# A change to a kernel

A Trainium2 kernel in Tile. Each change is traced through the code before it is run; then its result is given, and at the end why.

## The inputs

From the reference program:

~~~python
D_MODEL = 1024
BATCH = 1
SEQ = 512
DEPTH = 2
GRID_W = 64
CTX_LEN = 256
EPS = 1e-6
LN_EPS = 64e-5
MIX_W = D_MODEL
CHUNK = 128
A_GROUPS = 4
A_WIDTH = MIX_W // 2
A_GDIM = A_WIDTH // A_GROUPS
B_HEAD = 64
B_WIDTH = MIX_W // 2
B_HEADS = B_WIDTH // B_HEAD
DECAY_LORA = 64
AAA_LORA = 64
GATE_LORA = 128
C_WIDTH = MIX_W
C_HEADS = 4
C_HEAD = C_WIDTH // C_HEADS
QKV_BLOCK = 4
C_CHUNK = 128
D_FF = 2816
N_EVEN = (DEPTH + 1) // 2
N_ODD = DEPTH // 2
AB_IN = 2 * A_WIDTH + 3 * B_WIDTH + 2 * DECAY_LORA + 2 * AAA_LORA + GATE_LORA
C_IN = 2 * C_WIDTH + 4 * C_HEADS
kernel_name = 'hybrid_gmlp_rwkv7_mlstm_dit_block'
_first_inputs = setup_inputs
_narrow_inputs = setup_inputs
~~~

The reference program's inputs, by name, type and shape:

~~~text
x: float32 [1, 512, 1024]
c: float32 [1, 1024]
ctx: float32 [1, 256, 1024]
c_ctx: float32 [1024]
ada_w: float32 [2, 1024, 6144]
ada_b: float32 [2, 6144]
norm_mix_pre: float32 [2, 1024]
norm_mix_post: float32 [2, 1024]
norm_ffn_pre: float32 [2, 1024]
norm_ffn_post: float32 [2, 1024]
ffn_up: float32 [2, 1024, 5632]
ffn_conv: float32 [2, 3, 3, 2816]
ffn_conv_b: float32 [2, 2816]
ffn_down: float32 [2, 2816, 1024]
ab_w_in: float32 [1, 1024, 2944]
ab_w_out: float32 [1, 1024, 1024]
a_ws: float32 [1, 4, 128, 128]
a_bs: float32 [1, 4, 128]
a_gv: float32 [1, 4, 128]
b_shift: float32 [1, 3, 1536]
b_w0: float32 [1, 2, 512]
b_w_up: float32 [1, 2, 64, 512]
b_a0: float32 [1, 2, 512]
b_a_up: float32 [1, 2, 64, 512]
b_g_up: float32 [1, 128, 512]
b_kk: float32 [1, 512]
b_ka: float32 [1, 512]
b_rk: float32 [1, 8, 64]
b_ln_g: float32 [1, 8, 64]
b_ln_b: float32 [1, 8, 64]
c_w_in: float32 [1, 1024, 2064]
c_w_out: float32 [1, 1024, 1024]
c_conv: float32 [1, 3, 1024]
c_conv_b: float32 [1, 1024]
c_wq: float32 [1, 256, 4, 4]
c_wk: float32 [1, 256, 4, 4]
c_wv: float32 [1, 256, 4, 4]
c_bi: float32 [1, 2, 4]
c_bf: float32 [1, 2, 4]
c_norm: float32 [1, 4, 256]
c_skip: float32 [1, 1024]
~~~

## The kernel

This version passes the check below. Parts that the changes do not touch are left out, as marked.

~~~python
import math
from contextlib import ExitStack, nullcontext
import numpy as np
import concourse.bass as bass
import concourse.tile as tile
from concourse import mybir
F32 = mybir.dt.float32
F32R = mybir.dt.float32r
AF = mybir.ActivationFunctionType
ALU = mybir.AluOpType
PSUM = bass.MemoryType.PSUM
DRAM = bass.MemoryType.DRAM
P = 128
D = 1024
KT = 8
T = 768
TC = 256
TL = 512
EPS = 1e-6
LN_EPS = 64e-5
NH = 22
EH = math.exp(-0.5)
class _Cols:
    def __init__(self):
        self.n = 0
        self.at = {}
    def add(self, name, k):
        self.at[name] = (self.n, k)
        self.n += k
PC = _Cols()
# ... lines 31 to 43 left out
PF = _Cols()
# ... lines 45 to 47 left out
PM = _Cols()
# ... lines 49 to 53 left out
CC = _Cols()
# ... lines 55 to 57 left out
def build(tc, *args, **kw):
    with ExitStack() as ctx:
        _build(ctx, tc, *args, **kw)
def _build(ctx, tc, xall, par, cst, ada_w, ada_t, w_in, w_out, ffn_up, ffn_down, lora, wsT, a_bs, c_in, c_gate, c_out, mneg, parf, parm, out):
    nc = tc.nc
    cp = ctx.enter_context(tc.tile_pool(name="const", bufs=1))
    dr = ctx.enter_context(tc.tile_pool(name="dram", bufs=1, space=DRAM))
    sm = ctx.enter_context(tc.tile_pool(name="small", bufs=1))
    pp = ctx.enter_context(tc.tile_pool(name="psum", bufs=1, space=PSUM))
    turn = {}
    def bank(name, role):
        turn[role] = turn.get(role, -1) + 1
        return pp.tile([P, 512], F32, tag=role[turn[role] % len(role)], name=name)
    par_s = cp.tile([P, PC.n], F32, name="par_s")
    nc.scalar.dma_start(par_s, par)
    cst_s = cp.tile([P, CC.n], F32, name="cst_s")
    nc.scalar.dma_start(cst_s, cst)
    def pc(name, i=0, n=1):
        o, k = PC.at[name]
        return par_s[:, o + i:o + i + n]
    def cc(name):
        o, k = CC.at[name]
        return cst_s[:, o:o + k]
    ident = cc("ident")
    eps_t = cp.tile([P, 4], F32, name="eps_t")
# ... lines 83 to 86 left out
        pool, rawp, raw, hi, lo = None, None, 2, 2, 2
        sub = nc.vector
    def load_raw(src, name, pool=None, w=1024):
        raw = (pool or strm.rawp).tile([P, 1024], F32, tag="raw", name=f"raw_{name}", bufs=strm.raw)[:, :w]
        nc.sync.dma_start(raw if len(src.shape) == 2 else raw.rearrange("p (a t) -> p a t", t=src.shape[-1]), src)
        return raw
    def load_w(src, name, pool=None, bufs=2, rawp=None, fine=False):
        raw = load_raw(src, name, rawp)
        pool, nh, nl = (pool, bufs, bufs) if pool else (strm.pool, strm.hi, strm.lo)
        hi = pool.tile([P, 1024], F32R, tag="hi", name=f"hi_{name}", bufs=nh)
        lo = pool.tile([P, 1024], F32R, tag="lo", name=f"lo_{name}", bufs=nl)
        for c in (slice(0, 1024),) if not fine else (slice(0, 512), slice(512, 1024)):
            nc.scalar.activation(hi[:, c], raw[:, c], AF.Copy)
            strm.sub.tensor_tensor(lo[:, c], raw[:, c], hi[:, c].bitcast(F32), ALU.subtract)
        return hi, lo
    def split(h, hi, lo):
        nc.vector.tensor_copy(hi, h)
        nc.vector.tensor_tensor(lo, h, hi.bitcast(F32), ALU.subtract)
    mm = nc.tensor.matmul
    V = nc.vector
    A = nc.scalar
    G = nc.gpsimd
    silu = cp.tile([P, KT, 32], F32, name="silu")
# ... lines 110 to 112 left out
    mod = [cp.tile([P, 2, 48], F32, name=f"mod{l}") for l in range(2)]
    def ada_gen(g, pool, tag, rawb, cols=1024, rtag="araw", width=None):
        n = min(2048, 5120 - g * 2048)
        m = n // 512
        pb = bank(f"ada_{g}", tag)
        for kt in range(KT):
            for c0 in range(0, n, cols):
                pl = pool[(c0 // cols) % len(pool)] if isinstance(pool, list) else pool
                raw = pl.tile([P, width or cols], F32, tag=rtag, name=f"ada{g}{kt}{c0}", bufs=rawb)[:, :cols]
# ... lines 122 to 128 left out
        sb = (pool[0] if isinstance(pool, list) else pool).tile([P, width or 512], F32, tag=rtag, name=f"adasb_{g}", bufs=rawb)[:, :512]
# ... lines 130 to 138 left out
    srow = dr.tile([16, P], F32, name="srow")
    def silu_rows(role):
        t = sm.tile([P, 2, KT], F32, tag="srt", name="srt")
        V.tensor_copy(t, silu[:, :, 0:2].rearrange("p k c -> p c k"))
        pt = bank("srp", role)
        nc.tensor.transpose(pt[0:16, 0:P], t.rearrange("p c k -> p (c k)"), ident)
        r = sm.tile([16, P], F32, tag="ggr", name="srr")
        V.tensor_copy(r, pt[0:16, 0:P])
        nc.scalar.dma_start(srow, r)
    def ada_sums(rows, place):
# ... lines 149 to 152 left out
        for i in range(56):
            l, c = divmod(i + 40, 48)
            o = PC.at[f"ada_b{l}"][0] + c
            acc = sm.tile([P, 2, 2], F32, tag="aac", name=f"aac{i}", bufs=3)
# ... lines 157 to 166 left out
    def scale_vec(l, which):
        t = cp.tile([P, 2, 8], F32, name=f"gsc{l}{which}")
        nm = ("mix_pre", "ffn_pre")[which] + str(l)
        mi = (1, 4)[which]
        for cnd in range(2):
            nc.vector.scalar_tensor_tensor(t[:, cnd, :], mod[l][:, cnd, mi * 8:mi * 8 + 8], 1.0,
                                           pc(nm, 0, 8), ALU.add, ALU.mult)
        gsc[(l, which)] = t
    def rstd_of(a, b, name):
        r = sm.tile([P, 1], F32, tag="rstd", name=f"rstd_{name}", bufs=6)
        G.tensor_scalar(r, a, b, EPS, ALU.add, ALU.add)
        G.tensor_tensor(r, r, eps_t[:, 2:3], ALU.pow)
        return r
    def rstd_from(ss, name, inv_n, np_=P):
        r = sm.tile([P, 1], F32, tag="rstd", name=f"rstd_{name}", bufs=6)
        nc.gpsimd.tensor_scalar(r, ss, inv_n, EPS, ALU.mult, ALU.add)
        nc.gpsimd.tensor_tensor(r, r, eps_t[:, 2:3], ALU.pow)
        return r
    def norm_T(l, which, xt, hT, pool, scaled, t0, nt, cnd, role):
# ... lines 186 to 189 left out
        for i in range(t0, t0 + nt):
            q = []
            for hf in range(2):
                q.append(sm.tile([P, 1], F32, tag="sq", name=f"sn_{l}{which}{i}{hf}", bufs=12))
                j = pool.tile([P, 512], F32, tag="cv", name=f"nj_{l}{which}{i}{hf}", bufs=3)
# ... lines 195 to 201 left out
        for kt in range(KT):
# ... lines 203 to 205 left out
            h = pool.tile([P, 512], F32, tag="hf", name=f"hf_{l}{which}{t0}{kt}", bufs=2)
# ... lines 207 to 209 left out
    def proj_pass(unit, hT, name, role, g):
        wh = unit[0].rearrange("p (k c) -> p k c", k=KT)
        wl = unit[1].rearrange("p (k c) -> p k c", k=KT)
        p = bank(f"{'pc' if g else 'pl'}_{name}", role)[:, :(TL, TC)[g]]
        hh, hl = hT[2 * g:2 * g + 2]
        for kt in range(KT):
            mm(p, wh[:, kt, :], hh[:, kt], start=(kt == 0), stop=False)
            mm(p, wh[:, kt, :], hl[:, kt], start=False, stop=False)
            mm(p, wl[:, kt, :], hh[:, kt], start=False, stop=(kt == KT - 1))
        return p
    def proj_cm(unit, hT, name, role, ctx_too=True):
        return proj_pass(unit, hT, name, role, 0), proj_pass(unit, hT, name, role, 1) if ctx_too else None
    def h_tiles(pool, name, ctx_too=True):
        return [(pool[tg] if isinstance(pool, dict) else pool).tile([P, KT, w], F32R, tag=f"{tg}_{hl}", name=f"{name}_{tg}{hl}")
                for tg, w in (("lat", TL), ("ctx", TC))[:2 if ctx_too else 1] for hl in ("hi", "lo")]
    def conv3(dst, src, w0, w1, w2, n, bias=None):
        if bias is None:
            nc.scalar.activation(dst, src, AF.Copy, scale=w1)
        else:
            nc.scalar.activation(dst, src, AF.Identity, scale=w1, bias=bias)
        nc.vector.scalar_tensor_tensor(dst[:, 1:n], src[:, 0:n - 1], w0, dst[:, 1:n], ALU.mult, ALU.add)
        nc.vector.scalar_tensor_tensor(dst[:, 0:n - 1], src[:, 1:n], w2, dst[:, 0:n - 1], ALU.mult, ALU.add)
    mixd = dr.tile([8, P, T], F32, name="mixd")
    def woven(*gens):
        live = [[g[0], 0, g[1], g[2] if len(g) > 2 else 0.0] for g in gens]
        while live:
            k = min(range(len(live)), key=lambda j: live[j][3] + (1 - live[j][3]) * (live[j][1] + 0.5) / live[j][2])
            try:
                next(live[k][0])
                live[k][1] += 1
            except StopIteration:
                live.pop(k)
            yield
    def weave(*gens):
        for _ in woven(*gens):
            pass
    def part_of(g, n):
        for _ in range(n):
            next(g)
            yield
    def run(gen):
        for _ in gen:
            pass
    grow = [dr.tile([4, D], F32, name=f"grow{l}") for l in range(2)]
    def gate_rows(l, which, role):
        gg = sm.tile([P, 2, 8], F32, tag="gg", name=f"gg{l}{which}")
        m = (2, 5)[which] * 8
        nm = ("mix_post", "ffn_post")[which] + str(l)
        for cnd in range(2):
            V.tensor_tensor(gg[:, cnd], mod[l][:, cnd, m:m + 8], pc(nm, 0, 8), ALU.mult)
        pt = bank(f"ggt{l}{which}", role)
        nc.tensor.transpose(pt[0:16, 0:P], gg.rearrange("p a b -> p (a b)"), ident)
        gr = sm.tile([16, P], F32, tag="ggr", name=f"ggr{l}{which}")
        V.tensor_copy(gr, pt[0:16, 0:P])
        nc.sync.dma_start(grow[l][which * 2:which * 2 + 2].rearrange("r (k p) -> (r k) p", p=P), gr)
    with ExitStack() as lx:
        keep = lx.enter_context(tc.tile_pool(name="keep0", bufs=1))
        sgd = keep.tile([P, T], F32, name="sgd")
        tx = ExitStack()
        wkT = tx.enter_context(tc.tile_pool(name="inv0", bufs=1, side="right"))
        rx = ExitStack()
        wkR = rx.enter_context(tc.tile_pool(name="strm0", bufs=1, side="right"))
        hx = ExitStack()
        hp = hx.enter_context(tc.tile_pool(name="hT0", bufs=1, side="right"))
        hT = h_tiles(hp, "h0")
        strm.pool, strm.rawp, strm.sub = wkR, wkR, nc.gpsimd
        with ExitStack() as nx:
            npool = nx.enter_context(tc.tile_pool(name="nrm0", bufs=1))
            xt = [npool.tile([P, D], F32, tag="xt", name=f"x0_{i}", bufs=6) for i in range(6)]
# ... lines 279 to 284 left out
            xT = npool.tile([P, KT, T], F32, name="xT0")
            for (t0, nt, c0) in ((2, 4, 0), (0, 2, TL)):
                dgs = []
                for i in range(t0, t0 + nt):
                    ss = sm.tile([P, 1], F32, tag="ss", name=f"ss_00{i}", bufs=6)
                    j = npool.tile([P, D], F32, tag="nj", name=f"nj_00{i}")
# ... lines 291 to 313 left out
        wkS = lx.enter_context(tc.tile_pool(name="set3", bufs=1))
        ex = ExitStack()
        wkP = ex.enter_context(tc.tile_pool(name="prep0", bufs=1, side="right"))
        lw = wkP.tile([P, 1024], F32, name="lw")
        nc.scalar.dma_start(lw, lora[:, 0:1024])
        wsT_s = wkR.tile([P, 512], F32, name="wsT_s")
        scm = wkP.tile([P, T], F32, name="scm")
        G.memset(scm, 1.0)
        G.memset(scm.rearrange("p (c t) -> p c t", t=64)[:, :, 0:1], 0.0)
        hw0 = wkP.tile([P, 16], F32, name="hw0")
        V.tensor_scalar(hw0[:, 0:8], pc("w0", 0, 8), 0.5, None, ALU.mult)
        V.tensor_scalar(hw0[:, 8:16], pc("a0", 0, 8), 0.5, None, ALU.mult)
        hka = wkP.tile([P, 8], F32, name="hka")
# ... lines 327 to 331 left out
        twd = wkP.tile([P, T], F32, name="twd")
        adt = wkP.tile([P, T], F32, name="adt")
        prbank = lambda name: bank(name, "2435")
        def unit(col, name):
            return proj_cm(load_w(w_in[col], f"win{col}"), hT, name, "01")
        def lora_in(i, dst, fn, sc):
            pl, pcx = lps[i] if i < 2 else unit(20 + i, f"lora{i}")
            A.activation(dst[:, 0:TC], pcx, fn, scale=sc)
            A.activation(dst[:, TC:T], pl, fn, scale=sc)
        def conv_tile(col, pool, tag, name, bufs=1):
            pl, pcx = unit(col, name)
            y = pool.tile([P, T], F32, tag=tag, name=name, bufs=bufs)
            ci = col - 8
            for (a, n, src) in ((0, TC, pcx), (TC, TL, pl)):
                conv3(y[:, a:a + n], src, pc("shift0", ci), pc("shift1", ci), pc("shift2", ci), n)
            return y
        def bcast_mm(lhsT, rhs, name, bk):
            pb = bk(f"{name}b")
            mm(pb[:, :TC], lhsT, rhs[:, 0:TC], start=True, stop=True)
            pa = bk(f"{name}a")
            mm(pa, lhsT, rhs[:, TC:T], start=True, stop=True)
            return ((slice(0, TC), pb[:, :TC]), (slice(TC, T), pa))
        def rev(ap, d):
            return ap[:, ::-1] if d else ap
        st = {}
        setd = [dr.tile([P, 9216], F32, name=f"setd{ct}") for ct in range(3)]
        SET = (("RB", 3072), ("LB", 3072), ("TT", 1536), ("vT", T), ("bv", T))
        def set_tiles(pool, ct):
            return {k: pool.tile([P, n], F32, tag=k, name=f"{k}{ct}", bufs=1) for k, n in SET}
        def set_part(ct, k):
            o = 0
            for kk_, n in SET:
                if kk_ == k:
                    return setd[ct][:, o:o + n]
                o += n
        c3 = lambda t: t.rearrange("p (c t) -> p c t", t=64)
        def prep_e(ct, kT, rT):
            s = st[ct]
            W = lambda tag, name: wkP.tile([P, T], F32, tag=tag, name=f"{name}{ct}", bufs=TMP if tag == "tmp" else 1)
# ... lines 371 to 385 left out
            for d in range(2):
                n = f"{ct}_{d}"
                r0 = 64 * d
                def up(wofs, src, nm):
                    w = lw[r0:r0 + 64, wofs + ct * 128:wofs + ct * 128 + 128]
                    pb = prbank(f"{nm}b{n}")
                    mm(pb[:, :TC], w, src[r0:r0 + 64, 0:TC], start=True, stop=True)
                    pa = prbank(f"{nm}a{n}")
                    mm(pa, w, src[r0:r0 + 64, TC:T], start=True, stop=True)
                    return pa, pb[:, :TC]
                sl_l, sl_c = (slice(TC, T), slice(0, TC)) if d == 0 else (slice(0, TL), slice(TL, T))
# ... lines 397 to 409 left out
                Pe = wkP.tile([P, 12, 65], F32, tag="Pe", name=f"Pe{n}", bufs=2)
# ... lines 411 to 415 left out
                yield
                rb, lb = RBv[:, d * 12:d * 12 + 12], LBv[:, d * 12:d * 12 + 12]
                V.tensor_tensor(rb[:, :, 0, :], c3(rev(kk, d)), Pe[:, :, 0:64], ALU.mult)
                bt = W("tmp", f"bt{d}_")
                V.scalar_tensor_tensor(bt, a, 1.0, rev(kkh, d), ALU.add, ALU.mult)
                A.activation(a, a, AF.Identity, scale=hka[:, ct:ct + 1], bias=hka[:, 4 + ct:5 + ct])
                V.tensor_tensor(lb[:, :, 0, :], c3(bt), c3(Pi), ALU.mult)
                yield
                V.tensor_tensor(rb[:, :, 1, :], c3(rev(rT, d)), Pe[:, :, 1:65], ALU.mult)
                V.tensor_tensor(a, a, rev(kT, d), ALU.mult)
                V.tensor_tensor(lb[:, :, 1, :], c3(a), c3(Pi), ALU.mult)
# ... lines 427 to 438 left out
        def prep_n(ct):
# ... lines 440 to 442 left out
            NF = wkT.tile([P, 2, 32, 32], F32, tag="NF", name=f"NF{ct}")
            G.memset(NF[:, 0, 24:32, :], 0.0)
            for g8 in range(3):
                px, py = bank(f"nx{ct}{g8}", "23"), bank(f"ny{ct}{g8}", "45")
                for k in range(8):
                    u = g8 * 8 + k
                    mm(px[0:64, k * 64:k * 64 + 64], LBv[0:64, u, 0, :], RBv[0:64, u, 0, :], start=True, stop=True)
                    mm(py[64:128, k * 64:k * 64 + 64], LBv[64:128, u, 0, :], RBv[64:128, u, 0, :], start=True, stop=True)
                us = slice(g8 * 8, g8 * 8 + 8)
                for (pp, b0, e) in ((px, 0, A), (py, 64, V)):
                    p3 = pp.rearrange("p (u t) -> p u t", t=64)
                    cpy = e.copy if e is A else e.tensor_copy
# ... lines 455 to 463 left out
        def prep_t(ct, prbank):
            s = st[ct]
            NF = s["NF"]
            Ai = wkT.tile([P, 32, 32], F32, tag="Ai", name=f"Ai{ct}")
            V.transpose(Ai, NF[:, 0].rearrange("p u t -> p t u"))
            On = wkT.tile([P, 24, 32], F32, tag="On", name=f"On{ct}")
            V.transpose(On, NF[:, 1, 0:24])
            Ti = wkT.tile([P, 32, 32], F32, tag="Ti", name=f"Ti{ct}")
            G.memset(Ti, 0.0)
            G.memset(Ti.rearrange("p a b -> p (a b)")[:, 0:1024:33], 1.0)
            for s_ in range(31):
                m = 31 - s_
                for e, tag, c0, c1 in ((V, "fs", 0, min(s_ + 1, SPLIT)), (G, "fg", SPLIT, s_ + 1)):
# ... lines 477 to 479 left out
                    tp = wkT.tile([P, 272 if tag == "fs" else FGN], F32, tag=tag, name=f"{tag}{ct}{s_}")
# ... lines 481 to 486 left out
            Td = wkT.tile([P, 32, 32], F32, tag="Ai", name=f"Td{ct}")
            Tn = wkT.tile([P, 32, 32], F32, tag="Tn", name=f"Tn{ct}")
            V.transpose(Td, Ti)
            V.transpose(Tn, Ti.rearrange("p t s -> p s t"))
            s["TT"] = wkS.tile([P, 1536], F32, tag="TT", name=f"TT{ct}")
            TT = c3(s["TT"])
# ... lines 493 to 498 left out
            Wm = wkT.tile([P, 24, 32], F32, tag="Ai", name=f"Wm{ct}")
            for (u0, nu) in ((0, 16), (16, 8)):
                for b0 in (0, 64):
                    pw = prbank(f"w{ct}{u0}{b0}")
                    for k in range(nu):
                        mm(pw[b0:b0 + 32, k * 32:k * 32 + 32], On[b0 + 32:b0 + 64, u0 + k, :],
                           TT[b0 + 32:b0 + 64, u0 + k, 32:64], start=True, stop=True)
                    A.copy(Wm[b0:b0 + 32, u0:u0 + nu, :], pw[b0:b0 + 32, 0:nu * 32].rearrange("p (u t) -> p u t", t=32))
                yield
            for (u0, nu) in ((0, 16), (16, 8)):
                for b0 in (0, 64):
                    pw = prbank(f"t{ct}{u0}{b0}")
                    for k in range(nu):
                        mm(pw[b0:b0 + 32, k * 32:k * 32 + 32], Tn[b0:b0 + 32, :, u0 + k],
                           Wm[b0:b0 + 32, u0 + k, :], start=True, stop=True)
                    V.tensor_copy(TT[b0:b0 + 32, u0:u0 + nu, 32:64],
                                  pw[b0:b0 + 32, 0:nu * 32].rearrange("p (u t) -> p u t", t=32))
# ... lines 516 to 518 left out
        crit = lambda n: tc.high_priority(offset=n) if n else nullcontext()
        hsl = (slice(0, 64), slice(64, 128))
        def prep_g(ct, g):
            s = st[ct]
            n = f"{ct}{g}"
            rb, lb = s["rb"][g], s["lb"][g]
            AZ = ch.tile([P, 2, 8, 128], F32, tag="AZ", name=f"AZ{n}", bufs=4)
            for d in range(2):
                xs = [bank(f"az{n}{d}{h}", "01") for h in range(2)]
                for j in range(4):
                    for h in range(2):
                        mm(xs[h][:, j * 128:j * 128 + 128], lb(d, j)[hsl[h]], rb(d, j)[hsl[h]], start=True, stop=True)
                for h in range(2):
                    V.tensor_tensor(AZ[:, h, 4 * d:4 * d + 4], xs[h].rearrange("p (u t) -> p u t", t=128),
                                    maskA.unsqueeze(1).to_broadcast([P, 4, 128]), ALU.mult)
                yield
            LT = ch.tile([P, 8, 128], F32, tag="LT", name=f"LT{n}", bufs=4)
            W = ch.tile([P, 8, 2, 64], F32, tag="W", name=f"W{n}", bufs=4)
            Q0 = ch.tile([P, 8, 64], F32, tag="Q0", name=f"Q0{n}", bufs=4)
            for d in range(2):
                x = bank(f"lt{n}{d}", "01")
                for j in range(4):
                    nc.tensor.transpose(x[:, j * 128:j * 128 + 128], lb(d, j), ident)
                A.copy(LT[:, 4 * d:4 * d + 4], x.rearrange("p (u t) -> p u t", t=128))
                x = bank(f"vt{n}{d}", "01")
                for j in range(4):
                    c = (4 * g + j + 8 * d) % 12 * 64
                    nc.tensor.transpose(x[:, j * 128:j * 128 + 128], s["vp"][d][:, c:c + 128], ident)
                A.copy(W[64:128, 4 * d:4 * d + 4], x[64:128].rearrange("p (u h t) -> p u h t", h=2, t=64))
                yield
            x = bank(f"q0{n}", "01")
            for k in range(8):
                for h in range(2):
                    mm(x[hsl[h], k * 64:k * 64 + 64], AZ[64:128, h, k, 0:64], W[64:128, k, h], start=True, stop=True)
            A.copy(Q0, x.rearrange("p (u t) -> p u t", t=64))
            s["g"][g] = AZ, LT, W, Q0
            yield
        def chains(cts, y2):
            dh = [(d, h) for d in range(2) for h in range(2)]
            S = [None, None]
            roles = ("23", "45")
            for i in range(12):
                g, j = divmod(i, 4)
                us = (i, 12 + (8 + i) % 12)
                cks = (i, 11 - (8 + i) % 12)
                lane = []
                for k, ct in enumerate(cts):
                    s = st[ct]
                    AZ, LT, W, Q0 = s["g"][g]
                    n = f"{ct}_{i}"
                    lane.append((k, s, n, AZ, LT, W, Q0, bank(f"c{n}", "24"[k]), bank(f"e{n}", "35"[k])))
                reg = lambda b, q: b[:, q * 128:q * 128 + 128].rearrange("p (d t) -> p d t", d=2)
                out = lambda b, q, d, h, r=None: b[hsl[h if r is None else r], q * 128 + d * 64:q * 128 + d * 64 + 64]
                w2 = lambda tag, k, n, bufs=1: ch.tile([P, 2, 64], F32, tag=f"{tag}{k}", name=f"{tag}{n}", bufs=bufs)
                qs, sp = [None, None], [None, None]
                for k, s, n, AZ, LT, W, Q0, pb, pe in lane:
                    with crit(CR):
                        if i:
                            for d, h in dh:
                                mm(out(pb, 0, d, h), s["rb"][g](d, j)[hsl[h], 0:64], S[k][hsl[h], d], start=True, stop=True)
                            qs[k] = w2("Qs", k, n)
                            V.tensor_tensor(qs[k], reg(pb, 0), Q0[:, j:8:4], ALU.add)
                        if 0 < i < 11:
                            sp[k] = w2("SP", k, n)
                            G.tensor_tensor(sp[k], S[k], s["PL"][:, us[0]:us[1] + 1:us[1] - us[0]].unsqueeze(2).to_broadcast([P, 2, 64]), ALU.mult)
                yield
                for k, s, n, AZ, LT, W, Q0, pb, pe in lane:
                    with crit(CR):
                        for d, h in dh:
                            mm(out((pb, pe)[h], 1, d, 0), s["tt"][g](d, j)[hsl[h]],
                               qs[k][hsl[h], d] if i else Q0[hsl[h], 4 * d + j], start=True, stop=True)
                        A.copy(W[0:64, j:8:4, 0], reg(pb, 1)[0:64])
                        V.tensor_copy(W[0:64, j:8:4, 1], reg(pe, 1)[0:64])
                yield
                Sn = [None, None]
                for k, s, n, AZ, LT, W, Q0, pb, pe in lane:
                    if i < 11:
                        with crit(CR):
                            for d, h in dh:
                                mm(out(pb, 2, d, h), LT[:, 4 * d + j, h * 64:h * 64 + 64], W[:, 4 * d + j, h], start=True, stop=True)
                            Sn[k] = w2("S", k, n, 2)
                            for d in range(2):
                                pl = s["PL"][:, us[d]:us[d] + 1]
                                if i:
                                    V.scalar_tensor_tensor(Sn[k][:, d], reg(pb, 2)[:, d], pl, sp[k][:, d], ALU.mult, ALU.add)
                                else:
                                    V.tensor_scalar(Sn[k][:, d], reg(pb, 2)[:, d], pl, None, ALU.mult)
                yield
                first = i < 2 or 4 <= i < 8
                lo, hi = min(cks), max(cks)
                for k, s, n, AZ, LT, W, Q0, pb, pe in lane:
                    py = bank(f"y{n}", "6")
                    for d in range(2):
                        rv = lambda ap: ap[:, ::-1] if d else ap
                        for h in range(2):
                            o = out(py, 0, int(cks[d] == hi), h)
                            mm(o, W[:, 4 * d + j, h], rv(AZ[:, h, 4 * d + j, 64:128]), start=True, stop=not i)
                            if i:
                                mm(o, S[k][hsl[h], d], rv(s["rb"][g](d, j)[hsl[h], 64:128]), start=False, stop=True)
                    yv = c3(y2[:, k])[:, lo:hi + 1:hi - lo]
                    if first:
                        A.copy(yv, reg(py, 0))
                    else:
                        V.tensor_tensor(yv, reg(py, 0), yv, ALU.add)
                S = Sn
                yield
        def finish(cts, y2, roles):
            cbank = [lambda name, r=r: bank(name, r) for r in roles]
            parts = (slice(0, TC), slice(TC, T))
            work = []
            for k, ct in enumerate(cts):
                y, yc = y2[:, k], late["p"].tile([P, T], F32, tag="ep", name=f"yc{ct}", bufs=2)
                work.append((ct, yc, y, cbank[k]))
                for sl, pb in bcast_mm(cc("Cen"), y, f"cen{ct}", cbank[k]):
                    V.tensor_copy(yc[:, sl], pb)
# ... lines 634 to 651 left out
        def sgu(g):
            role = "7" if g == 3 else "67"
            pl, pcx = unit(g, f"u{g}")
            ug = wkR.tile([P, T], F32, tag="ug", name=f"ug{g}", bufs=1)
# ... lines 656 to 659 left out
            vg = wkR.tile([P, T], F32, tag="vg", name=f"vg{g}", bufs=1)
            A.activation(vg[:, 0:TC], pcx, AF.Gelu_apprx_tanh)
            A.activation(vg[:, TC:T], pl, AF.Gelu_apprx_tanh)
            bsb = wkR.tile([P, P], F32, tag="bsb", name=f"bsb{g}")
            nc.sync.dma_start(bsb, a_bs[:, g * 128:g * 128 + 128].to_broadcast([P, P]))
            yield
            for (t0, nt) in ((0, 2), (2, 4)):
                pt = bank(f"vt{g}{t0}", role)
                for i in range(nt):
                    tk = t0 + i
                    nc.tensor.transpose(pt[:, i * 128:i * 128 + 128], vg[:, tk * 128:tk * 128 + 128], ident)
                vns = []
                for i in range(nt):
                    tk = t0 + i
                    ss = sm.tile([P, 1], F32, tag="ss", name=f"sgss{g}{tk}", bufs=6)
                    vn = wkR.tile([P, P], F32, tag="vn", name=f"vn{g}{tk}", bufs=5)
                    A.activation(vn, pt[:, i * 128:i * 128 + 128], AF.Square, accum_out=ss)
                    r = rstd_from(ss, f"sg{g}{tk}", 1.0 / 128)
                    V.tensor_scalar(vn, pt[:, i * 128:i * 128 + 128], r, None, ALU.mult)
                    vns.append(vn)
                pz = bank(f"pz{g}{t0}", role)
                for i in range(nt):
                    mm(pz[:, i * 128:i * 128 + 128], vns[i], wsT_s[:, g * 128:g * 128 + 128], start=True, stop=True)
                w = nt * 128
                o = vg[:, t0 * 128:t0 * 128 + w]
# ... lines 685 to 692 left out
        def ada_job(jobs, pool, rawb, *how):
            for g in jobs:
                yield from ada_gen(g, pool, "7", rawb, *how)
        def kr(ct):
            st[ct] = {}
            for c0, tag in ((12, "kT"), (8, "rT")):
                st[ct][tag] = conv_tile(c0 + ct, wkP, tag, f"{tag}{ct}", 2)
                yield
        def v(ct):
            st[ct]["vT"] = conv_tile(16 + ct, wkS, "vT", f"vT{ct}")
            yield
        def chained(*gens):
            for g in gens:
                yield from g
        def start_prep(ct):
            PLt = keep.tile([P, 24], F32, name=f"PL{ct}")
            st[ct]["PL"] = PLt
            for k, n in SET:
                if k not in ("vT", "TT"):
                    st[ct][k] = wkS.tile([P, n], F32, tag=k, name=f"{k}{ct}")
            return prep_e(ct, st[ct]["kT"], st[ct]["rT"])
        TMP = 5
        SPLIT, FGN = 32, 1
# ... lines 716 to 720 left out
        SG = chained(*[sgu(g) for g in range(4)])
        def part(n):
            for _ in range(n):
                next(SG)
                yield
        NA = (4, 6, 6)
# ... lines 727 to 736 left out
        rx.close()
        T3 = prep_t(3, lambda name: bank(name, "7"))
        ch = lx.enter_context(tc.tile_pool(name="chain0", bufs=1))
        nc.sync.dma_start(set_part(2, "TT"), st[2]["TT"])
        CR = 60
        def load_v(ct):
            vp = [ch.tile([P, 64 + T], F32, tag=f"vp{d}", name=f"vp{ct}{d}", bufs=2) for d in range(2)]
            for d in range(2):
                G.memset(vp[d][:, 0:64], 0.0)
            if ct < 3:
                nc.sync.dma_start(vp[0][:, 64:], set_part(ct, "vT"))
            else:
                G.tensor_copy(vp[0][:, 64:], st[3]["vT"])
            G.tensor_copy(vp[1][:, 64:], vp[0][:, 64:][:, ::-1])
            st[ct]["vp"] = vp
        def load_g(ct, g):
            s = st[ct]
            for k, key, w in (("lb", "LB", 128), ("rb", "RB", 128), ("tt", "TT", 64)):
                if ct == 3:
                    f = lambda d, j, key=key, w=w: s[key].rearrange("p (u t) -> p u t", t=w)[:, (4 * g if d == 0 else 12 + (8 + 4 * g) % 12) + j]
                else:
                    t = ch.tile([P, 2, 4, w], F32, tag=key, name=f"{key}{ct}{g}", bufs=LBN if key == "LB" else 4)
# ... lines 759 to 764 left out
        def load_bv(ct):
            t = late["p"].tile([P, T], F32, tag="bv", name=f"bvr{ct}", bufs=2)
            nc.sync.dma_start(t, set_part(ct, "bv"))
            st[ct]["bv"] = t
        LBN = 2
        late = {}
        def inverse():
            yield from T3
            tx.close()
            late["p"] = lx.enter_context(tc.tile_pool(name="late0", bufs=1))
            late["lwg"] = late["p"].tile([P, 512], F32, name="lwg")
            nc.scalar.dma_start(late["lwg"], lora[:, 1024:1536])
        def preps(cts, g):
            for ct in cts:
                if g == 0:
                    load_v(ct)
                load_g(ct, g)
            for ct in cts:
                yield from prep_g(ct, g)
        ys = [ch.tile([P, 2, T], F32, name="y01")]
        pairs = ((0, 1), (2, 3))
        C = [chains(pairs[0], ys[0])]
# ... lines 787 to 789 left out
        for b, (k, g) in enumerate(blocks):
# ... lines 791 to 806 left out
            if b == 2:
                ys.append(late["p"].tile([P, 2, T], F32, name="y23"))
# ... lines 809 to 815 left out
    def gate_bcast(l, which, cnd, pool, name):
        gb = gbp.tile([P, D], F32, tag="gb", name=f"gb_{name}")
        r = which * 2 + cnd
        nc.sync.dma_start(gb, grow[l][r:r + 1, :].to_broadcast([P, D]))
        return gb
    def post(o, gb, xin, xout, pool, name, dst=None):
        sq = []
        for hf in range(2):
            q = sm.tile([P, 1], F32, tag="sq", name=f"sq_{name}{hf}", bufs=12)
            j = pool.tile([P, 512], F32, tag="cv", name=f"jk_{name}{hf}", bufs=3)
# ... lines 826 to 828 left out
        for hf in range(2):
            sl = slice(hf * 512, hf * 512 + 512)
            t = pool.tile([P, 512], F32, tag="cv", name=f"pt_{name}{hf}", bufs=3)
# ... lines 832 to 837 left out
        def step(i, k, w, lh, halves=(0, 1)):
            for hf in halves:
                c = slice(hf * 512, hf * 512 + 512)
                f, e = k == kord[0], k == kord[-1]
                j = tiles.index(i)
                hi, lo = lh[0][:, j * 128:j * 128 + 128], lh[1][:, j * 128:j * 128 + 128]
                mm(o[i][hf], hi, w[0][:, c], start=f, stop=False)
                mm(o[i][hf], hi, w[1][:, c], start=False, stop=False)
                mm(o[i][hf], lo, w[0][:, c], start=False, stop=e)
# ... lines 847 to 857 left out
    def ffn(l, xt, hT, ctx_too, after, final=None, beneath=None):
        with ExitStack() as fx:
            hidp = fx.enter_context(tc.tile_pool(name=f"fhid{l}", bufs=1))
            hid = [hidp.tile([P, NH, w], F32, tag=f"hid{g}", name=f"hid{l}{g}") for g, w in ((0, TL), (1, TC))[:2 if ctx_too else 1]]
            fpar = hidp.tile([P, PF.n], F32, name=f"fpar{l}")
            nc.scalar.dma_start(fpar, parf[l])
            sp = fx.enter_context(tc.tile_pool(name=f"fs{l}", bufs=1))
            fill = beneath(sp) if beneath else None
            for j in range(NH):
# ... lines 867 to 876 left out
                cv = sp.tile([P, TL], F32, tag="cv", name=f"cv{l}{j}", bufs=3)
# ... lines 878 to 892 left out
                if ctx_too:
                    cvc = sp.tile([P, TC], F32, tag="cvc", name=f"cvc{l}{j}", bufs=2)
# ... lines 895 to 900 left out
            def group(cnd):
# ... lines 902 to 904 left out
                def lhs(k):
                    hi = sp.tile([P, 512], F32R, tag="hhi", name=f"hhi{l}{cnd}{k}", bufs=3)[:, :w]
                    lo = sp.tile([P, 512], F32R, tag="hlo", name=f"hlo{l}{cnd}{k}", bufs=3)[:, :w]
                    A.activation(hi, hid[cnd][:, k], AF.Copy)
                    V.tensor_tensor(lo, hid[cnd][:, k], hi.bitcast(F32), ALU.subtract)
                    return hi, lo
                def done(i, o):
                    post(o, gb, xt[i], xt[i], sp, f"f{l}{i}", final[(i - 2) * 128:(i - 1) * 128] if l else None)
# ... lines 913 to 921 left out
            if ctx_too:
                g = group(1)
                run(part_of(g, 6))
                xs = hidp.tile([P, 4, D], F32, tag="hid0", name="xs_lat")
                after(sp, 0, lambda i: xs[:, i - 2])
                run(g)
                xc = hidp.tile([P, 2, D], F32, tag="hid1", name="xs_ctx")
                after(sp, 1, lambda i: xc[:, i])
    strm.sub, strm.hi, strm.lo = nc.vector, 3, 3
    xp = ctx.enter_context(tc.tile_pool(name="x", bufs=1))
    H = {tg: ctx.enter_context(tc.tile_pool(name=f"H{tg}", bufs=1, side="right")) for tg in ("lat", "ctx")}
    xcx = ExitStack()
    xcp = ctx.enter_context(tc.tile_pool(name="xc", bufs=1))
    xt = [(xcp if i < 2 else xp).tile([P, D], F32, name=f"x{i}") for i in range(6)]
    strm.pool = ctx.enter_context(tc.tile_pool(name="strm", bufs=1))
    gbp = ctx.enter_context(tc.tile_pool(name="gatebc", bufs=1))
    strm.rawp = ctx.enter_context(tc.tile_pool(name="strmr", bufs=1))
    with ExitStack() as ox:
        wrp = ox.enter_context(tc.tile_pool(name="worw", bufs=1))
        wp = [ox.enter_context(tc.tile_pool(name=f"wo{k}", bufs=1)) for k in range(KT)]
        op = ox.enter_context(tc.tile_pool(name="op0", bufs=1))
        aT = h_tiles(H, "a0")
        kord = [0, 1, 2, 3, 4, 5, 6, 7]
        W, gbs, xin = {}, {}, {}
# ... lines 946 to 954 left out
        def group(tiles, cnd, role):
            gb = gate_bcast(0, 0, cnd, op, f"o0{cnd}")
            def done(i, o):
                xin = op.tile([P, D], F32, tag="xin", name=f"xin{i}", bufs=2)
                nc.sync.dma_start(xin, xall[i])
                post(o, gb, xin, xt[i], op, f"o0{i}")
            return down(tiles, role, kord, lambda k: W[k], lambda k: [aT[2 * cnd + e][:, k] for e in range(2)],
                        f"o0{cnd}", 2, done)
# ... lines 963 to 966 left out
        wspare = lambda n, i: wp[n // 2].tile([P, D], F32, tag=("hi", "lo")[n % 2], name=f"xs0{i}")
# ... lines 968 to 970 left out
    xd = dr.tile([4, P, D], F32, name="xd")
    hT1 = []
    def to_layer1(pool, cnd, spare):
        if cnd == 0:
            hT1.extend(h_tiles(H, "h1"))
            norm_T(1, 0, xt, hT1, pool, spare, 2, 4, 0, "1357")
            for i in range(2, 6):
                nc.sync.dma_start(xd[i - 2], xt[i])
        else:
            norm_T(1, 0, xt, hT1, pool, spare, 0, 2, 1, "1357")
    def beneath(pool):
        def rows(q):
            return pool.tile([P, 512], F32, tag=("hhi", "hf")[q // 2], name=f"srb{q}", bufs=3 - q // 2)
        def place(name, kind):
            return pool.tile([P, 512], F32, tag=("hhi", "hlo")[kind == "raw"], name=name, bufs=3)
        return ada_sums(rows, place)
# ... lines 987 to 989 left out
    with ExitStack() as ox:
        with ExitStack() as lx:
            pk = lx.enter_context(tc.tile_pool(name="pers1", bufs=1))
            wk = lx.enter_context(tc.tile_pool(name="wk1", bufs=1))
            mpar = pk.tile([P, PM.n], F32, name="mpar")
            nc.scalar.dma_start(mpar, parm)
            def pm(name, i=0, n=1):
                o = PM.at[name][0]
                return mpar[:, o + i:o + i + n]
            R = 64
            csb = pk.tile([P, 8, 6], F32, name="csb")
            colt = pk.tile([P, 18, R], F32, name="colt")
            nmd = dr.tile([R, TL], F32, name="nmd")
            csd = dr.tile([R, 6], F32, name="csd")
            gx = ExitStack()
            rw = gx.enter_context(tc.tile_pool(name="rows", bufs=1, side="right"))
            cols = {}
            def gates():
                rn = rw.tile([R, 4, T], F32, name="rn")
# ... lines 1009 to 1011 left out
                RT = lambda name: rw.tile([R, T], F32, tag=name, name=name)
# ... lines 1013 to 1035 left out
                ms = rw.tile([R, 7], F32, name="ms")
# ... lines 1037 to 1043 left out
                def nat(dst, fn):
                    for d in range(2):
                        q = slice(32 * d, 32 * d + 32)
                        for (a, b) in ((0, TC), (TC, T)):
                            o = dst(q, a, b)
                            if o is not None:
                                fn(o[:, ::-1] if d else o, q, slice(a, b))
# ... lines 1051 to 1053 left out
                t1 = rw.tile([R, T], F32, tag="li", name="t1")
                t2 = rw.tile([R, T], F32, tag="lf", name="t2")
# ... lines 1056 to 1067 left out
                cs = rw.tile([R, 6], F32, name="cs")
# ... lines 1069 to 1085 left out
            cnh = wk.tile([P, 8], F32, name="cnh")
            V.tensor_scalar(cnh, pm("c_norm", 0, 8), 0.5, None, ALU.mult)
            skq = wk.tile([P, 8], F32, name="skq")
            V.tensor_scalar(skq, pm("c_skip", 0, 8), 0.25, None, ALU.mult)
            msk = wk.tile([P, 2, P], F32, name="msk")
# ... lines 1091 to 1093 left out
            def front(h):
                xcs, zs = [], []
                zt = (xp.tile([P, D], F32, tag="x2", name=f"z{h}") if h % 2 else
                      xcp.tile([P, D], F32, tag="x0", name=f"z{h}")).rearrange("p (k t) -> p k t", k=2)
                for k2 in range(2):
# ... lines 1099 to 1101 left out
                    xm = (xp.tile([P, T], F32, tag="x5", name=f"xm{ct}") if k2 else
                          wk.tile([P, T], F32, tag="xm", name=f"xm{ct}"))
                    cv = wk.tile([P, T], F32, tag="cv1", name=f"cv1{ct}")
# ... lines 1105 to 1107 left out
                    xc = (xp.tile([P, T], F32, tag=f"x{3 + k2}", name=f"xc{ct}") if h % 2 else
                          wk.tile([P, T], F32, tag="xc", name=f"xc{ct}", bufs=2))
# ... lines 1110 to 1122 left out
            def qkv(h):
                qT = xcp.tile([P, D], F32, tag="x1", name=f"qT{h}").rearrange("p (k t) -> p k t", k=2)
                kT = wk.tile([P, 2, TL], F32, tag="kT", name=f"kTc{h}")
                kt_ = [wk.tile([P, 6, 256], F32R, tag=f"ktok{e}", name=f"ktok{e}{h}") for e in range(2)]
                vt = wk.tile([P, 6, 258], F32, tag="vtok", name=f"vtok{h}")
                G.memset(vt[:, :, 256:258], 1.0)
                for k2 in range(2):
# ... lines 1130 to 1132 left out
                    for w in range(3):
                        b = wk.tile([P, 32, 4], F32, tag="bd", name=f"bd{ct}{w}", bufs=3)
# ... lines 1135 to 1159 left out
            def back(h):
                qT, kT, kt_, vt = qk[h]
                nmt = gbp.tile([P, D], F32, tag="gb", name=f"nmt{h}").rearrange("p (d t) -> p d t", d=2)
                for d in range(2):
                    nc.sync.dma_start(nmt[:, d], nmd[32 * d + h:32 * d + h + 1, :].to_broadcast([P, TL]))
                St = wk.tile([P, 4, P], F32, tag="St", name=f"St{h}")
# ... lines 1166 to 1171 left out
                hs = [wk.tile([P, 256], F32, tag="hsum", name=f"hs{h}{n}", bufs=4) for n in range(4)]
                seen = set()
                C = [None, None]
                for i in range(6):
                    for d in range(2):
                        n = i if d == 0 else (1 - i if i < 2 else 7 - i)
                        nm = f"{h}{i}{d}"
                        if n >= 2:
                            m = n - 2
                            Dm = wk.tile([P, P], F32, tag="Dm", name=f"Dm{nm}", bufs=2)
# ... lines 1182 to 1188 left out
                            it = wk.tile([P, 258], F32, tag="it", name=f"it{nm}", bufs=2)
# ... lines 1190 to 1193 left out
                            dn = sm.tile([P, 1], F32, tag="dn", name=f"dn{nm}", bufs=4)
# ... lines 1195 to 1202 left out
                        if i < 5:
                            vw = [wk.tile([P, 258], F32R, tag=f"vw{e}", name=f"vw{e}{nm}", bufs=2) for e in range(2)]
                            A.activation(vw[0], vt[:, n], AF.Copy, scale=col(3, n, d, h))
                            V.scalar_tensor_tensor(vw[1], vt[:, n], col(3, n, d, h), vw[0].bitcast(F32), ALU.mult, ALU.subtract)
                            Cn = C[d] or wk.tile([P, 2, 258], F32, tag=f"C{d}", name=f"C{nm}", bufs=1)
# ... lines 1208 to 1219 left out
            def head_out(h):
                hs, (xcs, zs) = hs4[h], hd[h]
                for m in range(4):
                    q = sm.tile([P, 1], F32, tag="ss", name=f"hq{h}{m}", bufs=6)
                    it = wk.tile([P, 258], F32, tag="it", name=f"hj{h}{m}", bufs=2)
# ... lines 1225 to 1240 left out
            op = ox.enter_context(tc.tile_pool(name="act1", bufs=1, side="right"))
            ah = op.tile([P, KT, TL], F32R, name="ah1")
            al = op.tile([P, KT, TL], F32R, name="al1")
# ... lines 1244 to 1251 left out
        with tc.tile_pool(name="op1", bufs=1) as op2:
            gb = gate_bcast(1, 0, 0, op2, "o1")
            def done(i, o):
                xin = op2.tile([P, D], F32, tag="xin", name=f"xin1{i}", bufs=4)
                nc.sync.dma_start(xin, xd[i - 2])
                xt[i] = xp.tile([P, D], F32, tag=f"x{i}", name=f"xb{i}")
                post(o, gb, xin, xt[i], op2, f"o1{i}")
# ... lines 1259 to 1261 left out
            norm_T(1, 1, xt, hT, op2, lambda i: op2.tile([P, D], F32, tag="xin", name=f"xs1{i}", bufs=4), 2, 4, 0, "02461357")
# ... lines 1263 to 1266 left out
    def put(name, v, cols=PC, dst=par):
        o, k = cols.at[name]
        dst[:, o:o + k] = np.ascontiguousarray(v.reshape(k, P).T)
# ... lines 1270 to 1300 left out
    def putc(name, v):
        o, k = CC.at[name]
        cst[:, o:o + k] = v
# ... lines 1304 to 1336 left out
def kernel(**inputs):
# ... lines 1338 to 1342 left out
    for name, a in packed.items():
        a = np.ascontiguousarray(a)
        arrays[f"in_{name}_dram"] = a
        args.append(nc.dram_tensor(f"in_{name}_dram", a.shape, mybir.dt.from_np(a.dtype), kind="ExternalInput").ap())
    out = nc.dram_tensor("out_0_dram", (TL, D), F32, kind="ExternalOutput").ap()
# ... lines 1348 to 1352 left out
~~~

## The check

Each version is built for the chip and then run in the instruction-level simulator with its race detector on. The run must end, and the outputs must be finite and agree with the reference within bounds. A version can fail by a data race, a semaphore race, a deadlock, NaN or inf, wrong values, a read of memory that it has not written, or a refusal by the build. The simulator fills memory that was never written with NaN and refuses most reads of bytes that still belong to an earlier tile. Tile gives a tile its slot at its first write; tiles of one tag take their slots in the order in which the code first writes them, while other ready work may be reordered; a deadlock over slots is found when the kernel is built. The race detector takes semaphore waits and drains, with what follows from them, as order. Queue order serves between TensorE's matmuls and transposes, except in the row-tile case below; on another engine it does not order a compute instruction's write after an earlier compute instruction's read, whatever the distance. It also counts as data races, when nothing orders them, two engines on one PSUM bank and 32-partition quadrant, reads included; two matmuls from different row tiles of one tiling mode into one bank and quadrant; and two Pool instructions in which different Q7 cores both read or both write the same 16 partitions, the cores being counted from each operand's start partition. A wait on an engine's compute instruction covers its earlier compute instructions. Most reads of SBUF or PSUM bytes last written under another tensor's name are refused, padding included.

## Change 1, to the kernel above

~~~diff
--- before.py
+++ after.py
@@ -556,42 +556,46 @@
         def chains(cts, y2):
             dh = [(d, h) for d in range(2) for h in range(2)]
             S = [None, None]
-            roles = ("23", "45")
             for i in range(12):
                 g, j = divmod(i, 4)
                 us = (i, 12 + (8 + i) % 12)
                 cks = (i, 11 - (8 + i) % 12)
                 lane = []
+                pe = bank(f"e{cts[0]}_{i}", "3")
                 for k, ct in enumerate(cts):
                     s = st[ct]
-                    AZ, LT, W, Q0 = s["g"][g]
                     n = f"{ct}_{i}"
-                    lane.append((k, s, n, AZ, LT, W, Q0, bank(f"c{n}", "24"[k]), bank(f"e{n}", "35"[k])))
+                    lane.append((k, s, n, *s["g"][g], bank(f"c{n}", "24"[k]), bank(f"y{n}", "56"[k])))
+                lo, hi = min(cks), max(cks)
+                rv = lambda ap, d: ap[:, ::-1] if d else ap
                 reg = lambda b, q: b[:, q * 128:q * 128 + 128].rearrange("p (d t) -> p d t", d=2)
                 out = lambda b, q, d, h, r=None: b[hsl[h if r is None else r], q * 128 + d * 64:q * 128 + d * 64 + 64]
                 w2 = lambda tag, k, n, bufs=1: ch.tile([P, 2, 64], F32, tag=f"{tag}{k}", name=f"{tag}{n}", bufs=bufs)
                 qs, sp = [None, None], [None, None]
-                for k, s, n, AZ, LT, W, Q0, pb, pe in lane:
+                for k, s, n, AZ, LT, W, Q0, pb, py in lane:
                     with crit(CR):
                         if i:
                             for d, h in dh:
                                 mm(out(pb, 0, d, h), s["rb"][g](d, j)[hsl[h], 0:64], S[k][hsl[h], d], start=True, stop=True)
                             qs[k] = w2("Qs", k, n)
                             V.tensor_tensor(qs[k], reg(pb, 0), Q0[:, j:8:4], ALU.add)
+                            for d, h in dh:
+                                mm(out(py, 0, int(cks[d] == hi), h), S[k][hsl[h], d], rv(s["rb"][g](d, j)[hsl[h], 64:128], d),
+                                   start=not d, stop=False, skip_group_check=True)
                         if 0 < i < 11:
                             sp[k] = w2("SP", k, n)
                             G.tensor_tensor(sp[k], S[k], s["PL"][:, us[0]:us[1] + 1:us[1] - us[0]].unsqueeze(2).to_broadcast([P, 2, 64]), ALU.mult)
                 yield
-                for k, s, n, AZ, LT, W, Q0, pb, pe in lane:
+                for k, s, n, AZ, LT, W, Q0, pb, py in lane:
                     with crit(CR):
                         for d, h in dh:
                             mm(out((pb, pe)[h], 1, d, 0), s["tt"][g](d, j)[hsl[h]],
                                qs[k][hsl[h], d] if i else Q0[hsl[h], 4 * d + j], start=True, stop=True)
                         A.copy(W[0:64, j:8:4, 0], reg(pb, 1)[0:64])
-                        V.tensor_copy(W[0:64, j:8:4, 1], reg(pe, 1)[0:64])
+                        V.tensor_copy(W[0:64, j:8:4, 1], reg(pe, k)[0:64])
                 yield
                 Sn = [None, None]
-                for k, s, n, AZ, LT, W, Q0, pb, pe in lane:
+                for k, s, n, AZ, LT, W, Q0, pb, py in lane:
                     if i < 11:
                         with crit(CR):
                             for d, h in dh:
@@ -605,16 +609,10 @@
                                     V.tensor_scalar(Sn[k][:, d], reg(pb, 2)[:, d], pl, None, ALU.mult)
                 yield
                 first = i < 2 or 4 <= i < 8
-                lo, hi = min(cks), max(cks)
-                for k, s, n, AZ, LT, W, Q0, pb, pe in lane:
-                    py = bank(f"y{n}", "6")
-                    for d in range(2):
-                        rv = lambda ap: ap[:, ::-1] if d else ap
-                        for h in range(2):
-                            o = out(py, 0, int(cks[d] == hi), h)
-                            mm(o, W[:, 4 * d + j, h], rv(AZ[:, h, 4 * d + j, 64:128]), start=True, stop=not i)
-                            if i:
-                                mm(o, S[k][hsl[h], d], rv(s["rb"][g](d, j)[hsl[h], 64:128]), start=False, stop=True)
+                for k, s, n, AZ, LT, W, Q0, pb, py in lane:
+                    for d, h in dh:
+                        mm(out(py, 0, int(cks[d] == hi), h), W[:, 4 * d + j, h], rv(AZ[:, h, 4 * d + j, 64:128], d),
+                           start=not i, stop=True, skip_group_check=True)
                     yv = c3(y2[:, k])[:, lo:hi + 1:hi - lo]
                     if first:
                         A.copy(yv, reg(py, 0))
~~~

### Trace

1. The diff, hunk by hunk.
 - `roles = ("23", "45")` goes. No printed line of `chains` uses it.
 - `pe = bank(f"e{cts[0]}_{i}", "3")` is now one tile per trip for both lanes. Before, each lane had its own, tags "3" and "5".
 - The lane tuple unpacks `*s["g"][g]` and carries `pb` (tags "2", "4") and `py` (tags "5", "6").
 - `lo, hi` and `rv` move to the top of the trip, and `rv` takes `d` as an argument.
 - The state part of y, four matmuls into `py` with `start=not d, stop=False`, moves beside the `Qs` step.
 - The second phase keeps its matmul target `out((pb, pe)[h], 1, d, 0)`, but the second copy reads `reg(pe, k)` instead of `reg(pe, 1)`.
 - The last phase issues only the W·AZ matmuls, with `start=not i`.

2. Tuple and names. `s["g"][g] = AZ, LT, W, Q0` has four members, so the lane tuple is k, s, n, AZ, LT, W, Q0, pb, py, nine in all. All four loops unpack nine names with `py` last. `pe` comes from the enclosing trip. `hi` is defined before its new early use in `int(cks[d] == hi)`. The names hold.

3. Accumulation in `py`. Does the second direction's matmul damage the first? For i = 1, g = 0, j = 1: us = (1, 21), cks = (1, 2), lo = 1, hi = 2. d = 0 writes columns 0:64 and d = 1 writes 64:128.
 `dh` gives the order (0,0), (0,1), (1,0), (1,1). (0,0) has start=True and writes partitions 0:64, so it clears the bits of the bank on quadrants 0 and 1. (0,1) does the same on quadrants 2 and 3.
 (1,0) and (1,1) have start=False and find their columns' bits clear, so they overwrite. The Trainium skill's PSUM page gives this as a working idiom: `first_mm` only on the first matmul of the bank and quadrant, with disjoint columns for the later groups.
 The last phase has start=False for i > 0, all bits set, and adds. At i = 0 the state matmuls are skipped. Four start=True matmuls write disjoint regions, and clearing bits leaves their data alone. The sum is the former one with its two terms swapped.

4. Reversal and middle or last trips. i = 6: g = 1, j = 2, us = (6, 14), cks = (6, 9). d = 0 goes to slot 0 and d = 1 to slot 1. i = 11: us = (11, 19), cks = (11, 4), hi = 11, so d = 0 goes to slot 1 (columns 64:128) and still has start=True, which clears its quadrants before d = 1 overwrites columns 0:64.
 Previously the moving operands were reversed for d = 1, and `rv(..., d)` does the same now.

5. Row tiles. In the y state matmuls h = 0 contracts partitions 0:64 into partitions 0:64, and h = 1 contracts 64:128 into 64:128. Different row tiles therefore meet different quadrants of `py`. In phase two h = 0 goes to `pb` and h = 1 to `pe`, both on output partitions 0:64. The shared `pe` receives only h = 1 matmuls, all from contraction rows 64:128, so two row tiles do not meet there either.

6. State lifetime. `S[k]` has tag `S0` or `S1` with two buffers. The early matmul reads the S of the preceding trip, before `Sn` of this trip is written. The removed late read only shortens that lifetime. This closes on `Sn[k] = w2("S", k, n, 2)`.

7. The shared `pe`, which regions are written? `out = b[hsl[...], q * 128 + d * 64 : q * 128 + d * 64 + 64]`. The call is `out((pb, pe)[h], 1, d, 0)`, with q = 1 constant.
 Lane k = 0, h = 1: d = 0 writes `pe[0:64, 128:192]` and d = 1 writes `pe[0:64, 192:256]`. Lane k = 1, h = 1 writes the same columns, 128:256. No other printed line writes `pe`.

8. Which regions are read? `reg(b, q)` is columns q·128 to q·128 + 128. Lane 0 copies `reg(pe, 0)[0:64]`, columns 0:128. Lane 1 copies `reg(pe, 1)[0:64]`, columns 128:256. Lane 1 reads what its own matmuls just wrote. Does anything fill columns 0:128 for lane 0? The `bank` call makes a fresh [P, 512] tile with tag "3" each trip. The only writes under this tile's name are those in step 7, all in 128:256. At i = 0 as at every later trip, columns 0:128 have no writer under the name `e0_{i}`. The read index was changed for the shared bank and the write index was not.

9. What lies in those bytes? Tag "3" was used before by tiles such as `nx{ct}{g8}` through the role "23", and by `prbank` tiles through "2435". `px[0:64, k * 64:k * 64 + 64]` fills all 512 columns of partitions 0:64 for its bank. So columns 0:128 hold data last written under another tile's name, or, if bank "3" had never taken such a tile, the never-written NaN fill. Either way the access is a read of bytes this tile does not own. From the second trip on they would still belong to the older owner, since the `e` tiles of preceding trips never write them.

10. Could the write of lane 1 rescue the read of lane 0? No: it targets 128:256 as well. Could the build stop first on a never-written tile? `pe` has its slot from lane 0's h = 1 matmul, ahead of the copy, so the tile as a whole is written.

11. Ordering in the bank. Lane 1's matmuls into `pe` come after lane 0's `V.tensor_copy` in code and address other columns. That is one bank and the same quadrants for TensorE and VectorE. Tile serializes any same-bank pair of two engines within a tensor, so no race is to be expected there. The cost is some overlap only.

12. Slots. The `py` tiles now span several yields, on tags "5" and "6". The next trip's `py` waits for this trip's evacuation `A.copy(yv, reg(py, 0))` or the V add, which depends on nothing of the next trip. The single `pe` is released after both copies of the trip, before the next trip's phase two. What the blocks loop and `finish` weave on these tags is left out, so no circular wait is shown by the printed lines. SBUF space is unchanged.

13. Operands. The V copy reads one PSUM input and writes SBUF. The matmuls write fp32 to PSUM within one bank. `skip_group_check=True` asks for the group check to be dropped. None is illegal on the printed lines.

14. Weighing. The y accumulation is sound. The fault in steps 7 to 9 is certain on every schedule and occurs at the first trip of the first pair, before any wrong output could be compared. The forecast is a refused read at lane 0's copy from `reg(pe, 0)`: bytes that this tile never wrote and that still belong to an earlier tile of tag "3". A build deadlock from the woven generators would come sooner, but nothing printed supports one.

Verdict before the run: it reads memory that it has not written, or goes out of bounds (chance of passing: 2 in 100).

### Result

The version read memory that it had not written, or went out of bounds.

~~~text
RuntimeError: Attempt to read data for psum tensor e0_0_3579 (id: 196) accessed memory that's potentially conflicting with
  - nx32_3263 (line 70, 
~~~

## Trying a fix

Steps 7 to 9 found it: `e0_0` is the shared `pe` at trip 0, read in columns it never wrote; `nx32` is `px` for `ct` 3, `g8` 2, the earlier owner. The message is cut after its line 70. The h = 1 write needs slot `k`; h = 0 keeps 1.

~~~diff
--- before.py
+++ after.py
@@ -590,5 +590,5 @@
                     with crit(CR):
                         for d, h in dh:
-                            mm(out((pb, pe)[h], 1, d, 0), s["tt"][g](d, j)[hsl[h]],
+                            mm(out((pb, pe)[h], (1, k)[h], d, 0), s["tt"][g](d, j)[hsl[h]],
                                qs[k][hsl[h], d] if i else Q0[hsl[h], 4 * d + j], start=True, stop=True)
                         A.copy(W[0:64, j:8:4, 0], reg(pb, 1)[0:64])
~~~

Lane 0 now writes and reads columns 0:128 of `pe`, lane 1 columns 128:256, both on partitions 0:64. `pb` keeps slot 1 and its read. Only one row tile reaches `pe`, and each result is read after its own matmuls. No space is added. The remaining risk is a fault the refusal hid: the `py` tiles held across yields on tags "5" and "6", or their split accumulation. The printed lines support neither, so a pass is likely. Chance of passing: 87 in 100.

The patched version passed the check.

The pass confirms that, once the h = 1 matmuls write slot `k`, lane 0's copy reads only columns that its own matmuls filled; the patched version was not run on a chip. The patch cures the fault, adds no wait of its own, keeps the shared `pe` and the early y matmuls, and gives up no part of the change. Setting lane 0's read back to `reg(pe, 1)` would also match the reads to the writes; that was not run. The hunks ran together, so none is proven alone.

## Why change 1 failed

The deciding rule is the check's stated one: most reads of bytes last written under another tensor's name are refused, and lane 0's `V.tensor_copy` is such a read. Before the change each lane had its own `pe`, and the write and the read both used q = 1, so every column read had been written under that tile's name.

On a chip the failing version would do harm: VectorE would copy unrelated PSUM contents into `W[0:64, j:8:4, 1]` of lane 0, which feeds the state and y matmuls (not run).

The trace in hindsight. Steps 7 and 8 decided it. Step 9 left two owners open, another tile's data or the never-written fill; the message points to the first, and to the first trip of the first pair. The doubt of step 12 about a circular wait over slots did not show: both versions were built and run. The accumulation of step 3 stands in the patched version, so the simulator accepts it. The patched version also keeps the shared tile of step 11, and no race was reported on it. Step 12 says itself that the weaving lines are left out.

To carry over. When lanes are merged into one tile, or an index into it changes on one side, compute the bytes of every instruction that writes the tile and compare them with each read, lane by lane.
